# A change to a kernel

A Trainium2 kernel in Tile. Each change is traced through the code before it is run; then its result is given, and at the end why.

## The inputs

From the reference program:

~~~python
D_MODEL = 1024
BATCH = 1
SEQ = 2048
DEPTH = 1
D_MIX = D_MODEL
D_CONV = D_MIX // 2
CONV_GROUPS = 8
CONV_WIDTH = 3
D_DELTA = D_MIX - D_CONV
DN_HEADS = 4
DN_HEAD_DIM = D_DELTA // DN_HEADS
DN_CONV_WIDTH = 4
DN_CHUNK = 64
N_GROUPS = 4
EXPERTS_PER_GROUP = 8
N_EXPERTS = N_GROUPS * EXPERTS_PER_GROUP
TOP_K = 2
D_EXPERT = D_MODEL // 4
MOE_BLOCK = 128
LN_EPS = 1e-5
RMS_EPS = 1e-6
DEEP_ALPHA = (2 * DEPTH) ** 0.25
DEEP_BETA = (8 * DEPTH) ** -0.25
IN_SPLITS = [D_CONV, D_CONV, D_CONV, 3 * D_DELTA, D_DELTA, DN_HEADS, DN_HEADS]
D_IN = sum(IN_SPLITS)
kernel_name = "hymba_conv_gdn_hiermoe_deepnorm_adaln"
_drawn_inputs = setup_inputs
def setup_inputs(seed: int = 0) -> dict:
    key = jax.random.key(seed)
    ks = jax.random.split(key, 24)
    f32 = jnp.float32
    nrm = lambda k, shape, s: jax.random.normal(k, shape, f32) * s
    dt = jnp.exp(jax.random.uniform(ks[10], (DEPTH, DN_HEADS), f32, math.log(1e-3), math.log(1e-1)))
    return {
        "x": nrm(ks[0], (BATCH, SEQ, D_MODEL), 1.0),
        "c": nrm(ks[1], (BATCH, D_MODEL), 1.0),
        "w_ada": nrm(ks[2], (DEPTH, D_MODEL, 6 * D_MODEL), D_MODEL ** -0.5),
        "b_ada": nrm(ks[3], (DEPTH, 6 * D_MODEL), 0.01),
        "w_in": nrm(ks[4], (DEPTH, D_MODEL, D_IN), D_MODEL ** -0.5),
        "conv_w": nrm(ks[5], (DEPTH, CONV_WIDTH, D_CONV), CONV_WIDTH ** -0.5),
        "conv_norm_w": 1.0 + nrm(ks[6], (DEPTH, D_CONV), 0.01),
        "dn_conv_w": nrm(ks[7], (DEPTH, DN_CONV_WIDTH, 3 * D_DELTA), DN_CONV_WIDTH ** -0.5),
        "dn_A_log": jnp.log(jax.random.uniform(ks[8], (DEPTH, DN_HEADS), f32, 1.0, 16.0)),
        "dn_dt_bias": dt + jnp.log(-jnp.expm1(-dt)),
        "dn_norm_w": 1.0 + nrm(ks[9], (DEPTH, DN_HEAD_DIM), 0.01),
        "w_out": nrm(ks[11], (DEPTH, D_MIX, D_MODEL), D_MIX ** -0.5 * DEEP_BETA),
        "ln1_g": 1.0 + nrm(ks[12], (DEPTH, D_MODEL), 0.01),
        "ln1_b": nrm(ks[13], (DEPTH, D_MODEL), 0.01),
        "w_grp": nrm(ks[14], (DEPTH, D_MODEL, N_GROUPS), D_MODEL ** -0.5),
        "b_grp": nrm(ks[15], (DEPTH, N_GROUPS), 0.01),
        "w_exp": nrm(ks[16], (DEPTH, D_MODEL, N_EXPERTS), D_MODEL ** -0.5),
        "b_exp": nrm(ks[17], (DEPTH, N_EXPERTS), 0.01),
        "w_gate": nrm(ks[18], (DEPTH, N_EXPERTS, D_MODEL, D_EXPERT), D_MODEL ** -0.5),
        "w_up": nrm(ks[19], (DEPTH, N_EXPERTS, D_MODEL, D_EXPERT), D_MODEL ** -0.5),
        "w_down": nrm(ks[20], (DEPTH, N_EXPERTS, D_EXPERT, D_MODEL), D_EXPERT ** -0.5 * DEEP_BETA),
        "ln2_g": 1.0 + nrm(ks[21], (DEPTH, D_MODEL), 0.01),
        "ln2_b": nrm(ks[22], (DEPTH, D_MODEL), 0.01),
    }
def setup_inputs(seed=0):
    import zlib
    import numpy as np
    out = dict(_drawn_inputs(seed))
    spreads = {}
    factors = {'b_ada': 3.171,
     'conv_norm_w': 8.0,
     'dn_norm_w': 8.0,
     'ln1_g': 3.837,
     'ln1_b': 3.66,
     'b_grp': 33.462,
     'b_exp': 8.0,
     'ln2_g': 30.684,
     'ln2_b': 31.103}
    for name, (base, spread) in spreads.items():
        noise = np.random.default_rng([zlib.crc32(name.encode()), seed]).standard_normal(out[name].shape)
        drawn = base * np.exp(spread * noise) if base else spread * noise
        out[name] = __import__('jax').numpy.asarray(drawn.astype(out[name].dtype))
    for name, factor in factors.items():
        out[name] = (out[name] * factor).astype(out[name].dtype)
    return out
~~~

## The kernel

This version passes the check below. Parts that the changes do not touch are left out, as marked.

~~~python
from contextlib import ExitStack
import numpy as np
import concourse.bacc as bacc
import concourse.bass as bass
import concourse.tile as tile
from concourse import mybir
from concourse.bass_utils import run_bass_kernel_spmd
F32 = mybir.dt.float32
F32R = mybir.dt.float32r
I32 = mybir.dt.int32
U32 = mybir.dt.uint32
BF = mybir.dt.bfloat16
AF = mybir.ActivationFunctionType
OP = mybir.AluOpType
PSUM = bass.MemoryType.PSUM
DRAM = bass.MemoryType.DRAM
P = 128
D = 1024
SEQ = 2048
KD = D // P
# ... lines 21 to 39 left out
def dram(ap, offset, dims):
    return bass.AP(tensor=ap.tensor, offset=ap.offset + offset, ap=[list(d) for d in dims])
class Layer:
    def __init__(self, tc, ctx, I, out):
        self.tc, self.nc, self.I, self.out = tc, tc.nc, I, out
        self.ctx = ctx
        p = self.pool
        self.const = p(name="const", bufs=1)
# ... lines 48 to 64 stand in the diff
        self.mixc = p(name="mixc", bufs=1)
        self.small = p(name="small", bufs=4)
    def t16(self, shape, dt=F32, name="b16"):
        return self.big.tile(shape, dt, tag="b16", name=name)
    def t4(self, shape=(P, 1024), dt=F32, name="w4"):
        return self.wp.tile(list(shape), dt, tag="w4", name=name)
    def raw4(self, shape, name="raw"):
        return self.rawp.tile(list(shape), F32, tag="raw", name=name)
    def t2(self, shape=(P, 512), dt=F32, name="m2"):
        return self.mid.tile(list(shape), dt, tag="m2", name=name)
    def p2(self, shape=(P, 512), dt=F32, name="p2"):
        return self.pm.tile(list(shape), dt, tag="p2", name=name)
    def acc(self, name="acc"):
        return self.pacc.tile([P, 512], F32, tag="acc", name=name)
    def gps(self, name="gps"):
        return self.pgd.tile([P, 512], F32, tag="gps", name=name)
    def rsqrt(self, out, x, shape, tag="rs"):
        i = self.small.tile(list(shape), I32, tag=tag + "i", name="rsi")
        t = self.small.tile(list(shape), F32, tag=tag + "t", name="rst")
        for _ in self.newton(out, x, i, t):
            pass
    def newton(self, out, x, i, t):
# ... lines 87 to 91 left out
        for _ in range(3):
# ... lines 93 to 98 left out
    def consts(self):
        nc, c = self.nc, self.const
        mk = lambda n, s=(P, P), dt=F32: self.mixc.tile(list(s), dt, name=n)
        self.ident = c.tile([P, P], F32, name="ident")
        self.U = mk("U")
        self.ones = c.tile([P, P], F32, name="ones")
        bon = self.t2((P, P), name="bon")
# ... lines 106 to 109 left out
        nc.vector.memset(self.ones, 1.0)
        one = self.ones
        def sel(out, in_, pattern, op, base, cm):
            g.affine_select(out, in_, pattern=pattern, compare_op=op, fill=0.0, base=base, channel_multiplier=cm)
        sel(self.ident, one, [[1, P]], OP.is_equal, 0, -1)
        sel(self.U, one, [[1, P]], OP.is_ge, 0, -1)
        lst = self.t2((P, P), name="lst")
# ... lines 117 to 131 left out
    def columns(self, rows):
        nc = self.nc
        n = sum(k for _, _, k in rows)
        t = self.t2((P, P), name="rows_in")
        o = 0
        for ap, off, k in rows:
            self.load(t[o:o + k], dram(ap, off, [[P, k], [1, P]]))
            o += k
        ps = self.prt.tile([P, 512], F32, tag="rt", name="cols")
        nc.tensor.transpose(ps[:, 0:n], t[0:n], self.ident[0:n, 0:n])
        return ps
    def load_small(self):
        nc, I, c = self.nc, self.I, self.const
        ps = self.columns([(I["c"], 0, KD), (I["b_ada"], 0, 16)])
# ... lines 146 to 149 left out
    def load_small2(self):
        nc, I, c = self.nc, self.I, self.const
# ... lines 152 to 155 left out
        ps = self.columns([(I["dn_conv_w"], 0, 48), (I["conv_w"], 0, 12), (I["conv_norm_w"], 0, 4), (I["dn_norm_w"], 0, 1)])
# ... lines 157 to 161 left out
        self.ba_raw = self.mixc.tile([P, KD, 8], F32, name="ba_raw")
        self.load(self.ba_raw, dram(I["w_in"], 3584, [[3592, P], [P * 3592, KD], [1, 8]]))
        self.alog = c.tile([P, H], F32, name="alog")
        self.load(self.alog, dram(I["dn_A_log"], 0, [[0, P], [1, H]]))
        self.dtb = c.tile([P, H], F32, name="dtb")
        self.load(self.dtb, dram(I["dn_dt_bias"], 0, [[0, P], [1, H]]))
    def ada_load(self, p):
        w = {}
        for k in range(0, KD, 2):
            for sec in range(2):
                t = w[sec, k] = self.t2((P, 2, 256), name="ada_w")
                self.load(t, dram(self.I["w_ada"], k * P * 6144 + sec * D + p * 256, [[6144, P], [P * 6144, 2], [1, 256]]))
        return w
    def ada_part(self, p, w):
        nc, v = self.nc, self.nc.vector
        acc = self.xp.tile([P, 2, 256], F32, tag="x", name="ada_acc")
        for k in range(KD):
            sc = self.cact[:, k:k + 1]
            for sec in range(2):
                x = w[sec, k - k % 2][:, k % 2]
                if k == 0:
                    v.tensor_scalar(acc[:, sec], x, sc, None, op0=OP.mult)
                else:
                    v.scalar_tensor_tensor(acc[:, sec], x, sc, acc[:, sec], op0=OP.mult, op1=OP.add)
        ps = self.prt.tile([P, 512], F32, tag="rt", name="mod_ps")
        for j in range(4):
            nc.tensor.matmul(ps[:, j:j + 1], acc[:, j // 2, j % 2 * P:(j % 2 + 1) * P], self.ones[:, 0:1], start=True, stop=True)
# ... lines 189 to 192 left out
    def begin(self):
        nc = self.nc
        self.mod1 = self.const.tile([P, 16], F32, name="mod1")
        self.x0 = [self.t16([P, 4, D], name="x0") for _ in range(2)]
# ... lines 197 to 200 left out
        for p in range(4):
            for q in self.qs:
                if p == 0:
                    self.wq.append(self.load_w(self.wlist[q], keep=self.load))
                c = slice(p * 256, p * 256 + 256)
                self.load(self.x0[q][:, :, c], dram(self.I["x"], 4 * q * P * D + p * 256, [[D, P], [P * D, 4], [1, 256]]))
            if p == 2:
                self.load_small2()
            after = self.ada_load(p + 1) if p < 3 else None
            if p == 0:
                self.wq.append(self.load_w(self.wlist[2], keep=self.load))
                for w in self.wq:
                    for q in self.qs:
                        if len(self.begun) < BEGIN:
                            self.begun[id(w), q] = self.acc() if len(self.begun) < 3 else self.gps("acc2")
# ... lines 216 to 218 left out
            ada = after
# ... lines 220 to 226 left out
        for x in h:
            for _ in x:
                pass
        self.wq.append(self.load_w(self.wlist[3], keep=self.load))
    def product(self, ps, w, q, k):
        for n, (a, b) in enumerate(((w[0], self.hhi), (w[0], self.hlo), (w[1], self.hhi))):
            self.nc.tensor.matmul(ps, a[:, k, :], b[q][:, k, :], start=k + n == 0, stop=k == KD - 1 and n == 2)
    def ada_rest(self):
        nc, I = self.nc, self.I
        for sec in range(4):
            for n in range(2):
                c0 = 2048 + sec * D + n * 512
                acc = self.adp.tile([P, 512], F32, tag="acc", bufs=1, name="ada2_acc")
                for k in range(KD):
                    w = self.adp.tile([P, 512], F32, tag="w", name="ada2_w")
                    ld = nc.sync.dma_start(w, I["w_ada"][0, k * P:(k + 1) * P, c0:c0 + 512])
                    self.tc.keep_in_program_order(ld)
                    sc = self.cact[:, k:k + 1]
                    if k == 0:
                        nc.vector.tensor_scalar(acc, w, sc, None, op0=OP.mult)
                    else:
                        nc.vector.scalar_tensor_tensor(acc, w, sc, acc, op0=OP.mult, op1=OP.add)
                    yield
                yield
                b = self.adp.tile([1, 512], F32, tag="w", name="ada2_b")
                nc.sync.dma_start(b, dram(I["b_ada"], c0, [[1, 1], [1, 512]]))
                ps = self.gps("ada2_ps")
                nc.tensor.matmul(ps[0:1, :], self.ones[:, 0:1], acc, start=True, stop=True)
                nc.vector.tensor_tensor(b, ps[0:1, :], b, op=OP.add)
                nc.sync.dma_start(dram(self.d_mod, sec * D + n * 512, [[1, 1], [1, 512]]), b)
                yield
    def make_h(self, q):
# ... lines 259 to 263 left out
        for p in range(4):
            if first:
                x = self.x0[q][:, :, p * 256:p * 256 + 256]
            else:
                x = self.xp.tile([P, 4, 256], F32, tag="x", name="x_in")
                nc.sync.dma_start(x, dram(self.I["x"], 4 * q * P * D + p * 256, [[D, P], [P * D, 4], [1, 256]]))
            pt = []
            for d in range(2):
                ps = self.gps("xT") if first else self.acc("xT")
# ... lines 273 to 288 left out
    def load_w(self, c0, n=P, keep=None):
        nc = self.nc
        raw = self.raw4((P, KD, n))
# ... lines 292 to 295 left out
        (nc.vector if keep is None else nc.gpsimd).tensor_tensor(lo, raw, hi.bitcast(F32), op=OP.subtract)
# ... lines 297 to 304 left out
        ps = self.begun.pop((id(w), q), None)
# ... lines 306 to 315 left out
    def beta_weights(self):
        nc, c = self.nc, self.const
        raw = self.ba_raw
# ... lines 319 to 323 left out
    def beta_gate(self, half):
# ... lines 325 to 327 left out
        st = self.ba_st
# ... lines 329 to 375 left out
    def qkv_tile(self, j):
        nc = self.nc
        w = self.next_w(1536 + j * P)
        for q in self.qs:
            ps = yield from self.proj(w, q)
            st = self.stg.tile([P, 516], F32, tag="st", name="st4")
# ... lines 382 to 404 left out
    def conv_group(self, j):
# ... lines 406 to 409 left out
        for q in self.qs:
# ... lines 411 to 414 left out
            st = self.stg.tile([P, 516], F32, tag="st", name="st3")
# ... lines 416 to 517 left out
    def heads_of(self, src, ci):
        grp, c8 = divmod(ci, 8)
        return dram(src[grp], c8 * H * P * P, [[P, P], [P * P, H], [1, P]])
    def zero_blocks(self):
        nc = self.nc
        z = self.t2(name="zeros")
        nc.gpsimd.memset(z, 0.0)
        for t in self.d_T:
            self.tc.keep_in_program_order(
                nc.sync.dma_start(dram(t, 0, [[4096, P], [512, 8], [1, 512]]), z[:, None, :].to_broadcast([P, 8, 512])))
    def gdn_inv(self, grp):
        nc = self.nc
        Nd = self.invp.tile([P, 32, 32], F32, tag="inv", name="Nd")
        blocks = lambda t, d: dram(t[grp], d * 32 * (P + 1), [[P * P, 32], [P, 32], [1, 32]])
        for d in range(4):
            nc.sync.dma_start(Nd[32 * d:32 * d + 32], blocks(self.d_N, d))
        T = self.invp.tile([P, 32, 32], F32, tag="inv", name="Tinv")
# ... lines 535 to 537 left out
        tmp = self.t2((P, 256), name="tmpinv")
        for i in range(31, 0, -1):
            n = 32 - i
            a = Nd[:, 0:i, i:i + 1].to_broadcast([P, i, n])
            b = T[:, i:i + 1, i:32].to_broadcast([P, i, n])
# ... lines 543 to 548 left out
        for _ in range(3):
            yield
        blk = lambda t, d: t[32 * d:32 * d + 32]
        for sd, fields in enumerate((((Nd, 2), (T, 3), (Nd, 0), (T, 2)), ((Nd, 0), (T, 1), (Nd, 1), (T, 3)))):
            for f, (t, d) in enumerate(fields):
                nc.gpsimd.dma_start(dram(self.d_op[grp], sd * 32 * 4096 + f * 32, [[128, 32], [4096, 32], [1, 32]]), blk(t, d))
# ... lines 555 to 558 left out
        self.bdn, self.bdz = (self.invp.tile([P, 2, 4, P], F32, tag="inv", name=n) for n in ("bdn", "bdz"))
        for t in (self.bdn, self.bdz):
            nc.gpsimd.memset(t, 0.0)
    def gdn_merge(self, c0):
# ... lines 563 to 567 left out
        at = lambda t, gg, row, col, n: dram(t, (g0 + gg) * P * P + row * P + col, [[P, n], [2 * P * P, 4], [1, n]])
        n1, n2 = self.bdn[:, 0], self.bdn[:, 1]
        z1, z2 = self.bdz[:, 0], self.bdz[:, 1]
        op = self.t2((P, 4, 4, 32), name="inv_op")
        for o, gg, pr in quarter:
            nc.sync.dma_start(op[o:o + 32], dram(self.d_op[grp], (1 - pr) * 32 * 4096 + (g0 + gg) * 128, [[4096, 32], [256, 4], [1, 128]]))
# ... lines 574 to 579 left out
        xt = self.t2((P, 2, 4, 64), name="inv_xt")
# ... lines 581 to 592 left out
        t = self.t2((P, 2, 4, 32), name="inv_t")
# ... lines 594 to 619 left out
    def gdn_b(self, ci):
# ... lines 621 to 623 left out
        def ld(src, name):
            t = self.t2((P, H, P), name=name)
            nc.sync.dma_start(t, src[ci])
            return t
        T = self.t2((P, H, P), name="Tm")
# ... lines 629 to 678 left out
        sz = self.t2((P, H, P), name="szb")
        q, off = divmod(ci, 4)
        nc.sync.dma_start(sz, dram(self.szT[q], off * P, [[QW, P], [P * QW, H], [1, P]]))
        yield
        pT = self.gps("oT")
        for h in range(H):
            nc.tensor.transpose(pT[:, h * P:(h + 1) * P], o[:, h], self.ident)
        nc.vector.scalar_tensor_tensor(fl(sz), pT, self.dnw, fl(sz), op0=OP.mult, op1=OP.mult)
        nc.sync.dma_start(dram(self.yT[q], 4 * P * QW + off * P, [[QW, P], [P * QW, H], [1, P]]), sz)
        yield
    def scratch(self):
# ... lines 690 to 695 left out
        self.d_mod = mk("d_mod", (4, D))
# ... lines 697 to 702 left out
    def row(self, t, ap, off):
        return self.nc.sync.dma_start(t, dram(ap, off, [[0, P], [1, D]]))
    def mix_setup(self):
        nc, I = self.nc, self.I
        g, v = nc.gpsimd, nc.vector
        rows = self.t16([P, 4, D], name="rows")
        lg, lb, s2, h2 = (rows[:, i] for i in range(4))
# ... lines 710 to 715 stand in the diff
            v.scalar_tensor_tensor(s2, s2, 1.0, lg, op0=OP.add, op1=OP.mult)
            g.tensor_tensor(h2, h2, t, op=OP.add)
            self.nc.scalar.activation(lg, lg, AF.Copy, scale=ALPHA)
            self.nc.scalar.activation(lb, lb, AF.Copy, scale=ALPHA)
        return fold
    def load_wout(self):
        nc, I = self.nc, self.I
        g1 = self.xp.tile([P, D], F32, tag="x", name="gate1")
        self.row(g1, self.d_mod, 0)
        self.wo = []
        for n in range(2):
# ... lines 727 to 729 left out
            for k in range(0, KD, 2):
                r = self.raw4((P, 2, 512), name="wo_raw")
                nc.sync.dma_start(r, dram(I["w_out"], k * P * D + n * 512, [[D, P], [P * D, 2], [1, 512]]))
                nc.gpsimd.tensor_tensor(r, r, g1[:, None, c].to_broadcast([P, 2, 512]), op=OP.mult)
# ... lines 734 to 736 left out
            self.wo.append((hi, lo))
            while not self.second:
                yield
    def router_consts(self):
        nc, I, c = self.nc, self.I, self.mixc
        self.wr = c.tile([P, KD, 40], F32, name="wr")
        self.br = c.tile([P, 40], F32, name="br")
        nc.vector.memset(self.wr[:, :, 4:8], 0.0)
        nc.vector.memset(self.br[:, 4:8], -3.0e38)
        for a, n, w, b in ((0, 4, "w_grp", "b_grp"), (8, 32, "w_exp", "b_exp")):
            self.tc.keep_in_program_order(nc.sync.dma_start(self.wr[:, :, a:a + n], dram(I[w], 0, [[n, P], [n * P, KD], [1, n]])))
            self.tc.keep_in_program_order(nc.sync.dma_start(self.br[:, a:a + n], dram(I[b], 0, [[0, P], [1, n]])))
# ... lines 749 to 755 left out
        nc.gpsimd.affine_select(self.Us, self.ones, pattern=[[1, P]], compare_op=OP.is_gt, fill=0.0, base=0, channel_multiplier=-1)
# ... lines 757 to 759 left out
        b = self.t2((1, 2, 16), I32, name="bits_i")
# ... lines 761 to 764 left out
        self.entries = []
        e = self.t2((P, 512), I32, name="none")
        nc.gpsimd.memset(e, NONE)
        nc.sync.dma_start(dram(self.d_list, 0, [[2048, P], [512, 4], [1, 512]]), e[:, None, :].to_broadcast([P, 4, 512]))
    def mix_load(self, t):
        nc = self.nc
        q, off = divmod(t, 4)
        raw = self.raw4((P, KD, P), name="y_raw")
        nc.sync.dma_start(raw, dram(self.yT[q], off * P, [[QW, P], [P * QW, KD], [1, P]]))
        x = self.xp.tile([P, D], F32, tag="x", name="x_t")
        nc.sync.dma_start(x, self.I["x"][0, t * P:(t + 1) * P, :])
        hi = self.t4((P, KD, P), F32R, name="y_hi")
        nc.scalar.activation(hi, raw, AF.Copy)
        lo = self.t4((P, KD, P), F32R, name="y_lo")
        nc.vector.tensor_tensor(lo, raw, hi.bitcast(F32), op=OP.subtract)
        self.ready[t] = hi, lo, x
    def mix_tile(self, t):
# ... lines 782 to 786 left out
        slots = ((0, 7), (1, 3)) if t % 2 else ((1, 1), (1, 5)) if 0 < t < NT - 2 else ((0, 3), (0, 7), (1, 3))
        for n in range(2):
            ps = self.acc("mix")
# ... lines 790 to 795 left out
            self.mix_sum(t, n, ps, x)
# ... lines 797 to 802 left out
        self.finish_x(t, x)
        def logits():
            self.logits(t, h)
            self.finish(t, h)
        self.later.append(logits)
        if t % 2:
            self.later += [lambda: self.route(t - 1), lambda: self.rank(t - 1)]
        if t == 0:
            self.later.insert(0, self.router_bias)
    def mix_product(self, ps, hi, lo, n, k):
        for i, (a, b) in enumerate(((hi, 0), (hi, 1), (lo, 0))):
            self.nc.tensor.matmul(ps, a[:, k, :], self.wo[n][b][:, k, :], start=k + i == 0, stop=k == KD - 1 and i == 2)
    def stats(self, t):
        sm = lambda n, w=1: self.small.tile([P, w], F32, tag="n_" + n, bufs=2, name=n)
        self.st_ = sm("st", 2), sm("nm"), sm("ssq"), sm("ve"), sm("hv"), sm("t"), self.small.tile([P, 1], I32, tag="n_i", bufs=2, name="rsi")
    def mix_sum(self, t, n, ps, x):
        xs = x[:, n * 512:(n + 1) * 512]
        self.nc.vector.scalar_tensor_tensor(xs, xs, ALPHA, ps, op0=OP.mult, op1=OP.add, accum_out=self.st_[0][:, n:n + 1])
    def center(self, t, x, lo, h, parts=1):
        nc, v = self.nc, self.nc.vector
        st, nm, ssq = self.st_[:3]
        v.tensor_scalar(nm, st[:, 0:1], st[:, 1:2], -1.0 / D, op0=OP.add, op1=OP.mult)
# ... lines 825 to 828 left out
    def ln_root(self, t):
# ... lines 830 to 838 left out
        for _ in range(3):
            v.scalar_tensor_tensor(w, rs, hv, rs, op0=OP.mult, op1=OP.mult)
            v.scalar_tensor_tensor(rs, w, 1.5, rs, op0=OP.add, op1=OP.mult)
    def finish(self, t, h):
        self.nc.vector.scalar_tensor_tensor(h, h, self.roots[:, t:t + 1], self.B2, op0=OP.mult, op1=OP.add)
        self.nc.sync.dma_start(self.d_h2[t * P:(t + 1) * P, :], h)
    def finish_x(self, t, x):
        v = self.nc.vector
        v.scalar_tensor_tensor(x, x, self.means[t], self.Ga, op0=OP.add, op1=OP.mult)
        v.scalar_tensor_tensor(x, x, self.roots[:, t:t + 1], self.Ba, op0=OP.mult, op1=OP.add)
        self.nc.sync.dma_start(self.d_xa[t * P:(t + 1) * P, :], x)
    def last_tile(self):
        nc, v, t = self.nc, self.nc.vector, NT - 1
        hi, lo, x = self.ready.pop(t)
        x0, h0 = self.last
        assert not self.later
# ... lines 855 to 884 stand in the diff
        self.route(t, 1)
        self.rank_count(t, 1)
        self.rank_sums(1)
        self.rank_place(t, 1)
# ... lines 889 to 900 stand in the diff
        o = t % 2 * 40
        self.products_sum(self.pl[:, o:o + 40], self.products_turn(h))
    def products_turn(self, h):
        nc = self.nc
        hT = []
        for n in range(2):
            ps = self.acc("hT")
            for i in range(4):
                nc.tensor.transpose(ps[:, i * P:(i + 1) * P], h[:, (4 * n + i) * P:(4 * n + i + 1) * P], self.ident)
            s = self.p2(name="hTs")
            nc.scalar.activation(s, ps, AF.Copy)
            hT.append(s)
        return hT
    def products_sum(self, out, hT):
        for k in range(KD):
            self.nc.tensor.matmul(out, hT[k // 4][:, (k % 4) * P:(k % 4 + 1) * P], self.wr[:, k, :], start=k == 0, stop=k == KD - 1)
    def route(self, t, w=2):
        nc = self.nc
        v = nc.vector
        pl = self.pl
        X = mybir.AxisListType.X
        tl = lambda n, s, dt=F32: self.small.tile([P] + list(s), dt, tag="r_" + n, bufs=2 if n in ("ent", "pi", "ge", "d", "ew") else 1, name=n)
        sm = self.rs_ = lambda n, s, dt=F32: tl(n, (2,) + tuple(s[1:]), dt)[:, 0:w]
        lg = sm("lg", (2, 40))
        for j in range(w):
            v.scalar_tensor_tensor(lg[:, j], pl[:, 40 * j:40 * j + 40], self.roots[:, t + j:t + j + 1], self.br, op0=OP.mult, op1=OP.add)
# ... lines 927 to 938 left out
        v.tensor_tensor(oh, self.iota[:, None, 0:4].to_broadcast([P, w, 4]), gi[:, :, None].to_broadcast([P, w, 4]), op=OP.is_equal)
        t84 = sm("t84", (2, 8, 4))
        for j in range(w):
            v.tensor_tensor(t84[:, j], lg[:, j, 8:40].rearrange("p (g e) -> p e g", g=4), oh[:, j, None, :].to_broadcast([P, 8, 4]), op=OP.mult)
        el = sm("el", (2, 8))
        v.tensor_reduce(el, t84, axis=X, op=OP.add)
# ... lines 945 to 954 left out
        for j in range(w):
            nc.gpsimd.tensor_copy(ent[:, j, :, 0], self.tok[:, t + j, 0:1].to_broadcast([P, 2]))
# ... lines 957 to 963 left out
    def rank(self, t):
        self.rank_count(t)
        self.rank_sums()
        self.rank_place(t)
    def rank_count(self, t, w=2):
        v, sm = self.nc.vector, self.rs_
        ge = sm("ge", (2, 2))
        v.tensor_copy(ge, self.j8[:, :, 0:2])
        v.scalar_tensor_tensor(ge, ge, float(NG), self.gi[:, :, None].to_broadcast([P, w, 2]), op0=OP.mult, op1=OP.add)
        o = sm("o", (2, 2, 32))
        for j in range(w):
            v.tensor_tensor(o[:, j], self.iota[:, None, :].to_broadcast([P, 2, 32]), ge[:, j, :, None].to_broadcast([P, 2, 32]), op=OP.is_equal)
        ob = sm("ob", (2, 32), BF)
        v.tensor_tensor(ob, o[:, :, 0], o[:, :, 1], op=OP.add)
        self.picks = ge, o, ob
    def rank_sums(self, w=2):
        pr, ob, mm = self.pl[:, 128:224], self.picks[2], self.nc.tensor.matmul
        mm(pr[:, 0:32], self.Us, ob[:, 0], start=True, stop=True)
        if w == 2:
            mm(pr[:, 32:64], self.ob, ob[:, 0], start=True, stop=False)
            mm(pr[:, 32:64], self.Us, ob[:, 1], start=False, stop=True)
        mm(pr[:, 64:96], self.ob, ob[:, 0], start=True, stop=w == 1)
        if w == 2:
            mm(pr[:, 64:96], self.ob, ob[:, 1], start=False, stop=True)
    def rank_place(self, t, w=2):
        nc, v, sm, ent, pr = self.nc, self.nc.vector, self.rs_, self.ent, self.pl[:, 128:224]
        ge, o, ob = self.picks
        rk = sm("rk", (2, 32))
        v.tensor_tensor(rk, pr[:, 0:32 * w].rearrange("p (j c) -> p j c", j=w), self.base[:, None, :].to_broadcast([P, w, 32]), op=OP.add)
        v.tensor_tensor(self.base, self.base, pr[:, 64:96], op=OP.add)
        for j in range(w):
            v.tensor_tensor(o[:, j], o[:, j], rk[:, j, None, :].to_broadcast([P, 2, 32]), op=OP.mult)
        pos = sm("pos", (2, 2))
        v.tensor_reduce(pos, o, axis=mybir.AxisListType.X, op=OP.add)
        v.scalar_tensor_tensor(pos, ge, float(SEQ), pos, op0=OP.mult, op1=OP.add)
        pi = sm("pi", (2, 2), I32)
        self.chain.append(v.tensor_copy(pi, pos))
        for j in range(w):
            for k in range(2):
                i = nc.gpsimd.indirect_dma_start(out=self.d_list, out_offset=bass.IndirectOffsetOnAxis(ap=pi[:, j, k:k + 1], axis=0),
                                                 in_=ent[:, j, k, :], in_offset=None)
                self.apart(i, self.entries)
    def apart(self, i, others):
        for j in others:
            self.tc.declare_no_dep(i.ins, j.ins, reason="places of their own")
        others.append(i)
    def after(self, i, others):
        for j in others:
# ... lines 1012 to 1022 stand in the diff
        self.pk = p(name="pk", bufs=1, space=PSUM)
    def load_up(self, e):
# ... lines 1025 to 1031 stand in the diff
    def load_first(self):
        nc, I = self.nc, self.I
        self.w_up, self.w_dn, self.raw_up, self.raw_dn = {}, {}, {}, {}
        r = self.t16([P, KD, 512], name="gu_raw0")
        for i, w in enumerate(("w_gate", "w_up")):
            nc.sync.dma_start(r[:, :, i * DE:(i + 1) * DE], dram(I[w], 0, [[DE, P], [P * DE, KD], [1, DE]]))
        self.raw_up[0] = [r[:, k:k + 2] for k in range(0, KD, 2)]
        self.raw_up[1] = []
        for k in range(KD):
            r = self.t2((P, 1, 512), name="gu_raw1")
            for i, w in enumerate(("w_gate", "w_up")):
# ... lines 1043 to 1049 stand in the diff
        nc = self.nc
        hi = self.t16([P, KD, 512], F32R, name="gu_hi")
        lo = self.t16([P, KD, 512], F32R, name="gu_lo")
        self.w_up[e] = hi, lo
        raw = self.raw_up.pop(e)
        n = KD // len(raw)
        for k, r in enumerate(raw):
# ... lines 1057 to 1068 left out
    def gather(self, idx, hr):
        return self.nc.gpsimd.indirect_dma_start(out=hr, out_offset=None, in_=self.d_h2,
                                                 in_offset=bass.IndirectOffsetOnAxis(ap=idx[:, 0:1], axis=0),
                                                 bounds_check=SEQ - 1, oob_is_err=False)
    def blank(self, t):
        self.nc.scalar.activation(t, self.ones[:, None, :].to_broadcast([P, KD, P]), AF.Copy, scale=0.0)
    def turn(self, hr):
        for k in range(KD):
            self.nc.tensor.transpose(self.pTs[k // 4][:, k % 4], hr[:, k * P:(k + 1) * P], self.ident)
# ... lines 1078 to 1095 left out
    def hidden(self, ps, idx):
        nc = self.nc
        h = self.hp.tile([P, DE], F32, tag="hid", name="hid", bufs=2)
# ... lines 1099 to 1104 left out
    def hidden_turn(self, h):
        for k in range(2):
            self.nc.tensor.transpose(self.phs[:, k], h[:, k * P:(k + 1) * P], self.ident)
    def hidden_turned(self):
        nc, ps = self.nc, self.phs
# ... lines 1110 to 1112 left out
        nc.vector.tensor_tensor(lo, ps, hi.bitcast(F32), op=OP.subtract)
# ... lines 1114 to 1129 left out
    def scatter(self, y, idx, e=None):
        i = self.nc.gpsimd.indirect_dma_start(out=self.d_xa, out_offset=bass.IndirectOffsetOnAxis(ap=idx[:, 0:1], axis=0),
                                              in_=y, in_offset=None, bounds_check=SEQ - 1, oob_is_err=False, compute_op=OP.add)
        if e is not None:
# ... lines 1134 to 1136 left out
            self.scatters.append((e, i))
    def moe(self):
        nc, tc, mc = self.nc, self.tc, self.mc
        E = mybir.EngineType
# ... lines 1141 to 1145 left out
        nc.vector.tensor_reduce(sets, two, axis=mybir.AxisListType.X, op=OP.add)
# ... lines 1147 to 1149 left out
        def when(e, engines, work):
            if not 0 <= e < NE:
                return
            if engines not in masks:
                masks[engines] = [nc.values_load(mask[0:1, i:i + 1], engines=engines, min_val=0, max_val=(1 << 16) - 1,
                                                 skip_runtime_bounds_check_because="a sum of bits") for i in range(2)]
            with tc.If((masks[engines][e // 16] & (1 << e % 16)) > 0):
                work()
        PE, AV, DVE, POOL = (E.PE,), (E.Activation, E.DVE), (E.DVE,), (E.Pool,)
# ... lines 1159 to 1164 left out
        hr = [self.hrp.tile([P, D], F32, tag="hr", name="hr") for _ in range(2)]
        for t in hr + second:
            self.blank(t)
        idx = []
        for j in range(2):
            t = mc.tile([P, NE, 4], I32, name=f"idx{j}")
            idx.append(t)
# ... lines 1172 to 1181 stand in the diff
        pd = lambda e, j: [pds[(4 * e + 2 * j + n) % 3] for n in range(2)]
        def fetch(e, j):
            rows[e, j] = r = second[e % 2] if j else hr[e] if e < 2 else self.hrp.tile([P, D], F32, tag="hr", name="hr")
# ... lines 1185 to 1191 stand in the diff
            entries(j, 6, NE, self.entries + first)
        self.after(self.row(self.gate2, self.d_mod, 3 * D), first)
        self.load_up(3)
        def turned(e, j):
            xT[e, j] = self.turned(self.pTs)
        def act(e, j):
# ... lines 1198 to 1208 left out
        when(0, PE, lambda: turn(0, 1))
        when(0, AV, lambda: turned(0, 1))
        last = NE - 1
        for e in range(NE):
# ... lines 1213 to 1216 left out
            if e + 2 < NE:
                self.load_down(e + 2)
            if e + 4 < NE:
                self.load_up(e + 4)
# ... lines 1221 to 1224 left out
            if e < last:
                gate_up(e, 0)
                for _ in range(3):
# ... lines 1228 to 1233 left out
                when(e - 1, PE, lambda: self.hidden_turn(hid[e - 1, 1]))
                when(e - 1, AV, lambda: cols(e - 1, 1))
                for _ in su:
                    pass
# ... lines 1238 to 1241 left out
                when(e, PE, lambda: gate_up(e, 1))
                when(e, AV, lambda: act(e, 1))
                when(e - 1, PE, lambda: down(e - 1, 1))
                when(e - 1, DVE, lambda: out(e - 1, 1))
                when(e + 1, PE, lambda: turn(e + 1, 1))
# ... lines 1247 to 1249 left out
            for _ in sd:
                pass
            self.tail_rows()
            when(e - 1, PE, lambda: self.hidden_turn(hid[e - 1, 1]))
            when(e - 1, AV, lambda: cols(e - 1, 1))
            when(e, PE, lambda: gate_up(e, 1))
# ... lines 1256 to 1261 left out
            when(e - 1, PE, lambda: down(e - 1, 1))
            when(e - 1, DVE, lambda: out(e - 1, 1))
            when(e - 1, POOL, lambda: store(e - 1, 1))
            when(e, PE, lambda: self.hidden_turn(hid[e, 1]))
# ... lines 1266 to 1268 left out
            when(e, PE, lambda: down(e, 1))
            when(e, DVE, lambda: out(e, 1))
# ... lines 1271 to 1275 left out
    def overflow_plan(self):
        nc, mc = self.nc, self.mc
        v = nc.vector
        X = mybir.AxisListType.X
# ... lines 1280 to 1292 left out
        v.tensor_tensor(mt, self.base[:, :, None].to_broadcast([P, 32, 14]),
                        thr[:, None, :].to_broadcast([P, 32, 14]), op=OP.is_gt)
        yield
        v.tensor_reduce(ov, mt, axis=X, op=OP.add)
# ... lines 1297 to 1306 left out
        for n in range(2):
            c = slice(16 * n, 16 * n + 16)
            v.tensor_tensor(me, a[:, None, :].to_broadcast([P, 16, 32]), io[:, c, None].to_broadcast([P, 16, 32]), op=OP.is_le)
            yield
            v.tensor_reduce(eb[:, c], me, axis=X, op=OP.add)
            yield
            v.tensor_tensor(me, me, ov[:, None, :].to_broadcast([P, 16, 32]), op=OP.mult)
            yield
            v.tensor_reduce(pb[:, c], me, axis=X, op=OP.add)
# ... lines 1316 to 1330 left out
    def overflow(self):
        nc, tc, mc = self.nc, self.tc, self.mc
        most = mc.tile([1, 1], F32, name="most")
        nc.vector.tensor_reduce(most, self.base[0:1, :], axis=mybir.AxisListType.X, op=OP.max)
        some = mc.tile([1, 1], I32, name="some")
        nc.vector.tensor_scalar(some, most, 2.0 * P, None, op0=OP.is_gt)
        n = nc.values_load(some[0:1, 0:1], min_val=0, max_val=1)
        with tc.For_i(0, n, 1):
            for _ in self.overflow_plan():
                pass
            self.overflow_blocks()
    def overflow_blocks(self):
        nc, tc, I, g = self.nc, self.tc, self.I, self.nc.gpsimd
        n = nc.values_load(self.nov[0:1, 0:1], min_val=0, max_val=32)
        def rows(out, src, idx):
            g.indirect_dma_start(out=out, out_offset=None, in_=src, in_offset=bass.IndirectOffsetOnAxis(ap=idx, axis=0))
        with tc.For_i(0, n, 1):
            it = self.hp.tile([P, 2, KD], I32, tag="ovi", name="ovi", bufs=1)
            g.tensor_tensor(it[:, 0], self.koff, self.plan[:, 1, 0:1].to_broadcast([P, KD]), op=OP.add)
# ... lines 1350 to 1357 stand in the diff
            for k in range(2):
                rows(raw[2][:, k], dram(I["w_down"], 0, [[D, NE * DE], [1, D]]), it[:, 1, k:k + 1])
            self.raw_up["ov"], self.raw_dn["ov"] = [r[:, k:k + 2] for r in raw[:2] for k in (0, 2)], raw[2]
            for parts in (self.split_up("ov"), self.split_down("ov")):
                for _ in parts:
                    pass
            hr = self.yp.tile([P, D], F32, tag="y", name="ov_hr")
            self.blank(hr)
            self.gather(ent, hr)
            self.gate_up(self.turned(self.turn(hr)), self.w_up["ov"], self.pgs[0])
            hT = self.hidden_T(self.hidden(self.pgs[0], ent))
            self.down(hT, self.w_dn["ov"], self.pds[0:2])
            self.scatter(self.put(self.pds[0:2]), ent)
            t = self.hp.tile([P, 3, 32], I32, tag="ovs", name="ovs", bufs=1)
# ... lines 1372 to 1378 stand in the diff
    def tail(self):
        nc = self.nc
        g, b = self.g2b2
        v, act = nc.vector, nc.scalar
        junk, stats = (self.hrp.tile([P, D], F32, tag="hr", name=n) for n in ("junk", "stats"))
# ... lines 1384 to 1387 left out
        for i in range(NT // 4):
            x = self.t16([P, 4, D], name="tail_x")
            for j in range(4):
                t = 4 * i + j
                nc.sync.dma_start(x[:, j], self.d_xa[t * P:(t + 1) * P])
                xs.append(x[:, j])
        t, cols = 0, self.pgs[0]
        for n, nv in TAIL:
            f = stats[:, 64 * len(groups):64 * len(groups) + 64]
            c = cols[:, 16 * len(groups):16 * len(groups) + 16]
            groups.append((t, n, nv, f[:, 0:24].rearrange("p (i c k) -> p i c k", i=2, c=2),
# ... lines 1399 to 1401 left out
        def sums(p):
            for t, n, nv, st, mv, sm, sq, nm, nb, rs, ve, hv, w in groups[p:p + 1]:
                for i in range(nv, n):
                    act.activation(junk, xs[t + i], AF.Identity, accum_out=sm[:, i:i + 1])
        def squares(p):
            for t, n, nv, st, mv, sm, sq, nm, nb, rs, ve, hv, w in groups[p:p + 1]:
# ... lines 1408 to 1411 left out
        def moments(p):
            for t, n, nv, st, mv, sm, sq, nm, nb, rs, ve, hv, w in groups[p:p + 1]:
                for i in range(nv):
                    for c in range(2):
                        v.bn_stats(st[:, i, c], xs[t + i][:, c * 512:c * 512 + 512])
                        yield
                    v.bn_aggr(mv[:, i], st[:, i])
                v.tensor_scalar(nm[:, 0:nv], mv[:, 0:nv, 0], -1.0, None, op0=OP.mult)
                v.tensor_scalar(ve[:, 0:nv], mv[:, 0:nv, 1], LN_EPS, None, op0=OP.add)
        def scales(p):
            for t, n, nv, st, mv, sm, sq, nm, nb, rs, ve, hv, w in groups[p:p + 1]:
# ... lines 1423 to 1441 left out
        def normal(p):
            t, n, nv, st, mv, sm, sq, nm, nb, rs, ve, hv, w_ = groups[p]
            for i in range(n):
                act.activation(xs[t + i][:, TS:], xs[t + i][:, TS:], AF.Identity, scale=rs[:, i:i + 1], bias=nb[:, i:i + 1])
        def affine(p):
            t, n, nv, st, mv, sm, sq, nm, nb, rs, ve, hv, w_ = groups[p]
            for i in range(t, t + n):
# ... lines 1449 to 1453 left out
                nc.sync.dma_start(dram(self.out, i * P * D, [[D, P], [1, D]]), x)
        def run(*works):
            for w in works:
                for _ in w:
                    pass
# ... lines 1459 to 1464 left out
        for p in range(len(groups)):
# ... lines 1466 to 1470 left out
            for big, k in ((moments(p + 2), 2), (affine(p), 1 if p + 2 < len(groups) else 2)):
                for _ in big:
                    for _ in range(k):
                        next(small, None)
            run(small)
    def main(self):
        self.begin()
        for half in range(2):
# ... lines 1479 to 1493 left out
            self.sides.append([self.gdn(half), RA if half == 0 else RB])
            for j in range(4):
                if half == 0 and j == 1:
                    self.sides.append([self.ada_rest(), ADA])
                yield from self.z_tile(j)
            for j in range(4):
                if j == 2 and half == 0:
                    self.sides.append([self.make_h(2), MH2])
                n = 0
                for _ in self.conv_group(j):
                    n += 1
                    if half == 0 and (j, n) == (3, 13):
                        self.sides.append([self.make_h(3), MH3])
                    if half == 1 and (j, n) == (3, 1):
                        self.sides.append([self.load_wout(), WO])
# ... lines 1509 to 1518 left out
        for t in range(NT):
            while self.gdn_done <= min(t + 1, NT - 1):
                self.step(self.sides[0])
            if t == NT - 4:
                self.load_first()
            if t < NT - 1:
# ... lines 1525 to 1533 stand in the diff
            yield from self.gdn_a(c0 + c)
        yield from self.gdn_inv(half)
        yield from self.gdn_merge(c0)
        for c in range(c0, c0 + 8):
            yield from self.gdn_b(c)
# ... lines 1539 to 1546 left out
    def drive(self):
        self.sides, self.later, self.gdn_done = [], [], 0
        for _ in self.main():
            for x in list(self.sides):
                x.append(x.pop() if len(x) > 2 else 0.0)
                x[2] += x[1]
                while x[2] >= 1 and x in self.sides:
                    x[2] -= 1
                    self.step(x)
        while self.sides:
            self.step(self.sides[0])
# ... lines 1558 to 1563 stand in the diff
            self.load_small()
            self.gdn_consts()
            self.hhi, self.hlo, self.wq, cols = {}, {}, [], []
            for j in range(4):
                cols += [1536 + (4 + j) * P, 1536 + j * P, 1536 + (8 + j) * P]
            cols += [3072 + j * P for j in range(4)]
            for j in range(4):
# ... lines 1571 to 1577 stand in the diff
                self.moe()
            with self.tc.manual_schedule(engines={mybir.EngineType.SP}):
                self.tail()
def build(tc, I, out):
    with ExitStack() as ctx:
        Layer(tc, ctx, I, out).run()
def kernel(**inputs):
    nc = bacc.Bacc("TRN2", target_bir_lowering=False, num_devices=1)
    arrays, I = {}, {}
    for name, a in inputs.items():
        a = np.ascontiguousarray(a)
        arrays[f"in_{name}_dram"] = a
        I[name] = nc.dram_tensor(f"in_{name}_dram", a.shape, mybir.dt.from_np(a.dtype), kind="ExternalInput").ap()
    out = nc.dram_tensor("out_0_dram", (1, SEQ, D), F32, kind="ExternalOutput").ap()
    with tile.TileContext(nc) as tc:
        build(tc, I, out)
    r = run_bass_kernel_spmd(nc, [arrays], core_ids=[0])
    return r.results[0]["out_0_dram"]
~~~

## The check

Each version is built for the chip and then run in the instruction-level simulator with its race detector on. The run must end, and the outputs must be finite and agree with the reference within bounds. A version can fail by a data race, a semaphore race, a deadlock, NaN or inf, wrong values, a read of memory that it has not written, or a refusal by the build. The simulator fills memory that was never written with NaN and refuses most reads of bytes that still belong to an earlier tile. Tile gives a tile its slot at its first write; tiles of one tag take their slots in the order in which the code first writes them, while other ready work may be reordered; a deadlock over slots is found when the kernel is built.

## Change 1, to the kernel above

~~~diff
--- before.py
+++ after.py
@@ -48,17 +48,19 @@
         self.dr = p(name="dr", bufs=1, space=DRAM)
         self.big = p(name="big", bufs=6)
     def pool(self, stack=None, **k):
-        return (stack or self.ctx).enter_context(self.tc.tile_pool(**k))
+        return (stack or self.ctx).enter_context(self.tc.tile_pool(reuse_waits="tile", **k))
     def mixer_pools(self, st):
         p = lambda **k: self.pool(st, **k)
         self.pacc = p(name="pacc", bufs=3, space=PSUM)
         self.pgd = p(name="pgd", bufs=4, space=PSUM)
         self.prt = p(name="prt", bufs=1, space=PSUM)
-        self.adp = p(name="adp", bufs=2)
-        self.stg = p(name="stg", bufs=2)
-        self.invp = p(name="invp", bufs=2)
+        self.early = ExitStack()
+        q = lambda **k: self.pool(self.early, side="right", **k)
+        self.adp = q(name="adp", bufs=2)
+        self.stg = q(name="stg", bufs=2)
+        self.invp = q(name="invp", bufs=2)
+        self.rawp = q(name="rawp", bufs=2)
         self.wp = p(name="wp", bufs=6)
-        self.rawp = p(name="rawp", bufs=2)
         self.xp = p(name="xp", bufs=2)
         self.mid = p(name="mid", bufs=11)
         self.pm = p(name="pm", bufs=6)
@@ -710,6 +712,9 @@
         for t, ap, off in ((lg, I["ln1_g"], 0), (lb, I["ln1_b"], 0), (s2, self.d_mod, 2 * D), (h2, self.d_mod, D)):
             self.row(t, ap, off)
         self.Ga, self.Ba, self.G2, self.B2 = lg, lb, s2, h2
+        self.b2_rows = self.t2((P, P), name="b2_rows")
+        for i, (ap, off) in enumerate(((self.d_mod, D), (self.d_mod, 2 * D), (I["ln1_b"], 0))):
+            nc.sync.dma_start(self.b2_rows[KD * i:KD * i + KD], dram(ap, off, [[P, KD], [1, P]]))
         def fold():
             t = self.raw4((P, D), name="rowt")
             v.scalar_tensor_tensor(t, s2, 1.0, lb, op0=OP.add, op1=OP.mult)
@@ -855,30 +860,35 @@
         self.stats(t)
         ps = [self.acc("mix")]
         mix = lambda n, a, b: [self.mix_product(ps[n], hi, lo, n, k) for k in range(a, b)]
-        mix(0, 0, 1)
+        self.load_down(0)
+        self.load_up(2)
+        mix(0, 0, 4)
         turned = self.products_turn(h0)
-        mix(0, 1, 6)
+        mix(0, 4, KD)
         self.pl = self.prt.tile([P, 512], F32, tag="rt", name="lg")
         self.products_sum(self.pl[:, 0:40], turned)
-        mix(0, 6, KD)
-        self.finish(t - 1, h0)
-        self.route(t - 1, 1)
-        self.rank_count(t - 1, 1)
-        self.mix_sum(t, 0, ps[0], x)
-        ps.append(self.acc("mix"))
-        mix(1, 0, 6)
-        self.rank_sums(1)
-        mix(1, 6, KD)
         whi, wlo = self.t16([P, KD, 512], F32R, name="gu_hi"), self.t16([P, KD, 512], F32R, name="gu_lo")
         self.w_up[0] = whi, wlo
         raw = self.raw_up.pop(0)
-        for k in range(0, KD, 2):
+        def high(k):
             nc.scalar.activation(whi[:, k:k + 2], raw[k // 2], AF.Copy)
-        self.rank_place(t - 1, 1)
+        self.finish(t - 1, h0)
+        self.mix_sum(t, 0, ps[0], x)
+        self.finish_x(t - 1, x0)
+        high(0)
+        high(2)
+        self.route(t - 1, 1)
+        self.rank_count(t - 1, 1)
+        high(4)
+        high(6)
+        ps.append(self.acc("mix"))
+        mix(1, 0, KD)
+        self.rank_sums(1)
         self.mix_sum(t, 1, ps[1], x)
         h = self.t4(name="h2")
         self.center(t, x, lo, h, 2)
         turned = self.products_turn(h)
+        self.rank_place(t - 1, 1)
         self.ln_root(t)
         self.pl = self.prt.tile([P, 512], F32, tag="rt", name="lg")
         self.products_sum(self.pl[:, 0:40], turned)
@@ -889,12 +899,20 @@
         self.finish(t, h)
         for k in range(0, KD, 2):
             v.tensor_tensor(wlo[:, k:k + 2], raw[k // 2], whi[:, k:k + 2].bitcast(F32), op=OP.subtract)
-        self.finish_x(t - 1, x0)
         self.finish_x(t, x)
     def router_bias(self):
+        nc, v = self.nc, self.nc.vector
         pl = self.prt.tile([P, 512], F32, tag="rt", name="lgb")
-        self.products_sum(pl[:, 0:40], self.products_turn(self.B2))
-        self.nc.vector.tensor_tensor(self.br, self.br, pl[:, 0:40], op=OP.add)
+        nc.tensor.transpose(pl[:, 0:24], self.b2_rows[0:24], self.ident[0:24, 0:24])
+        c = self.t2((P, 512), name="b2_cols")
+        v.tensor_copy(c[:, 0:24], pl[:, 0:24])
+        b2, prod = c[:, 0:KD], c[:, 64:384].rearrange("p (c k) -> p c k", c=40)
+        v.scalar_tensor_tensor(c[:, 8:16], c[:, 8:16], 1.0, c[:, 16:24], op0=OP.add, op1=OP.mult)
+        v.tensor_tensor(b2, b2, c[:, 8:16], op=OP.add)
+        v.tensor_tensor(prod, self.wr.rearrange("p k c -> p c k"), b2[:, None, :].to_broadcast([P, 40, KD]), op=OP.mult)
+        v.tensor_reduce(c[:, 384:424], prod, axis=mybir.AxisListType.X, op=OP.add)
+        nc.tensor.matmul(pl[:, 64:104], self.ones, c[:, 384:424], start=True, stop=True)
+        v.tensor_tensor(self.br, self.br, pl[:, 64:104], op=OP.add)
     def logits(self, t, h):
         if t % 2 == 0:
             self.pl = self.prt.tile([P, 512], F32, tag="rt", name="lg")
@@ -1012,11 +1030,11 @@
             self.tc.add_manual_dep(i.ins, j.ins.name, mybir.DependencyInfo(mybir.DependencyClass.Sync, mybir.DependencyReason.DATA))
     def moe_pools(self, st):
         p = lambda **k: self.pool(st, **k)
-        self.hrp = p(name="hrp", bufs=2)
-        self.rawp = p(name="raw8", bufs=6)
+        self.raws.append(p(name="raw8b", bufs=3))
         self.yp = p(name="yp", bufs=3)
         self.xtp = p(name="xtp", bufs=2)
         self.hp = p(name="hp", bufs=3)
+        self.hrp = p(name="hrp", bufs=2)
         self.mc = p(name="mc", bufs=1)
         self.small = p(name="small2", bufs=2)
         self.ph = p(name="ph", bufs=1, space=PSUM)
@@ -1025,7 +1043,7 @@
         nc, I = self.nc, self.I
         self.raw_up[e] = raw = []
         for k in range(0, KD, 4):
-            r = self.rawp.tile([P, 4, 512], F32, tag="raw", name="gu_raw")
+            r = self.raws[e % 2].tile([P, 4, 512], F32, tag="raw", name="gu_raw")
             for i, w in enumerate(("w_gate", "w_up")):
                 nc.sync.dma_start(r[:, :, i * DE:(i + 1) * DE], dram(I[w], (expert(e) * D + k * P) * DE, [[DE, P], [P * DE, 4], [1, DE]]))
             raw += [r[:, 0:2], r[:, 2:4]]
@@ -1043,7 +1061,7 @@
                 nc.sync.dma_start(r[:, 0, i * DE:(i + 1) * DE], dram(I[w], (expert(1) * D + k * P) * DE, [[DE, P], [1, DE]]))
             self.raw_up[1].append(r)
     def load_down(self, e):
-        r = self.rawp.tile([P, 2, D], F32, tag="raw", name="dn_raw")
+        r = self.raws[e % 2].tile([P, 2, D], F32, tag="raw", name="dn_raw")
         self.raw_dn[e] = r
         return self.nc.sync.dma_start(r, dram(self.I["w_down"], expert(e) * DE * D, [[D, P], [P * D, 2], [1, D]]))
     def split_up(self, e):
@@ -1172,10 +1190,9 @@
         def entries(j, a, b, deps):
             i = nc.sync.dma_start(idx[j][:, a:b], dram(self.d_list, a * SEQ * 4 + j * P * 4, [[4, P], [SEQ * 4, b - a], [1, 4]]))
             self.after(i, deps)
-        self.load_down(0)
-        for j in range(2):
-            entries(j, 0, 6, self.entries)
-        self.load_up(2)
+        entries(0, 0, 2, self.entries)
+        entries(0, 2, 6, self.entries)
+        entries(1, 0, 6, self.entries)
         self.load_down(1)
         at = lambda e, j: idx[j][:, e, :]
         rows, xT, hid, hT, y = {}, {}, {}, {}, {}
@@ -1185,7 +1202,7 @@
             return self.gather(at(e, j), r)
         first = [fetch(e, 0) for e in range(2)]
         for i in self.split_up(1):
-            self.after(i, self.entries[-1:])
+            pass
         for e in range(2):
             when(e, POOL, lambda: fetch(e, 1))
         for j in range(2):
@@ -1350,8 +1367,8 @@
             g.tensor_tensor(it[:, 1], self.koff, self.plan[:, 2, 0:1].to_broadcast([P, KD]), op=OP.add)
             ent = self.hp.tile([P, 4], I32, tag="ove", name="ove", bufs=1)
             rows(ent, self.d_list, self.plan[:, 0, 0:1])
-            raw = [self.rawp.tile([P, 4, 512], F32, tag="raw", name="ov_gu") for _ in range(2)]
-            raw.append(self.rawp.tile([P, 2, D], F32, tag="raw", name="ov_dn"))
+            raw = [self.raws[0].tile([P, 4, 512], F32, tag="raw", name="ov_gu") for _ in range(2)]
+            raw.append(self.raws[0].tile([P, 2, D], F32, tag="raw", name="ov_dn"))
             for k in range(KD):
                 for i, src in enumerate(("w_gate", "w_up")):
                     rows(raw[k // 4][:, k % 4, i * DE:(i + 1) * DE], dram(I[src], 0, [[DE, NE * D], [1, DE]]), it[:, 0, k:k + 1])
@@ -1372,7 +1389,7 @@
             g.tensor_copy(t, self.plan)
             g.tensor_copy(self.plan[:, :, 0:31], t[:, :, 1:32])
     def tail_rows(self):
-        gb = self.rawp.tile([P, 2, D], F32, tag="raw", name="ln2")
+        gb = self.raws[0].tile([P, 2, D], F32, tag="raw", name="ln2")
         self.g2b2 = gb[:, 0], gb[:, 1]
         for t, n in zip(self.g2b2, ("ln2_g", "ln2_b")):
             self.row(t, self.I[n], 0)
@@ -1525,9 +1542,10 @@
                 yield from self.mix_tile(t)
         while self.sides:
             self.step(self.sides[0])
+        self.early.close()
+        self.raws = [self.pool(self.late, name="raw8a", bufs=3, side="right")]
         E = mybir.EngineType
-        with self.tc.manual_schedule(engines={E.PE, E.Activation, E.DVE, E.SP}):
-            self.last_tile()
+        self.last_tile()
     def gdn(self, half):
         c0 = 8 * half
         for c in range(8):
@@ -1558,6 +1576,7 @@
     def run(self):
         self.second, self.ready = False, {}
         self.scratch()
+        self.late = ExitStack()
         with ExitStack() as st:
             self.mixer_pools(st)
             self.consts()
@@ -1571,7 +1590,7 @@
                 cols += [512 + j * P, 1024 + j * P, j * P]
             self.wlist = cols * 2
             self.drive()
-        with ExitStack() as st:
+        with self.late as st:
             self.moe_pools(st)
             E = mybir.EngineType
             with self.tc.manual_schedule(engines={E.PE, E.Activation, E.DVE, E.Pool, E.SP}):
~~~

### Trace

1. The hunks, in order.
- `pool` passes `reuse_waits="tile"`. `adp`, `stg`, `invp` and `rawp` go to `self.early`, `side="right"`.
- `mix_setup` adds `b2_rows`, one m2 tile of 512 bytes per partition, filled by three DMAs.
- `last_tile` reorders the mix products, `high`, `finish_x(t-1)` and `rank_place(t-1)`, and takes `load_down(0)` and `load_up(2)`.
- `router_bias` replaces eight transposes and eight matmuls with a column computation.
- `raw8` (6 slots) becomes `raws[0]` (right) and `raws[1]` (left), 3 slots each. `hrp` moves.
- `moe` splits the `entries` loads and drops the extra dependency on `split_up(1)`.
- `overflow_blocks` and `tail_rows` use `raws[0]`.
- `main` closes `early`, opens `raw8a` in `self.late`, and runs `last_tile` without `manual_schedule`.

2. Does `raw8a` fit where the right-hand pools stood? `adp` holds acc 2048 + w 2*2048 = 6144 bytes; `stg` 2*2080 = 4160 (2064 padded to a multiple of 32); `invp` 2*4096 = 8192; `rawp` 2*4096 = 8192. The sum is 26688. `raw8a` takes 3*4*512*4 = 24576, so it fits even with the left side unchanged. In the MoE phase 24576 + 24576 equals the old 6*8192, so that total does not grow.

3. Is an early pool used after `self.early.close()`? The line before it is `while self.sides: self.step(self.sides[0])`, so `ada_rest`, `gdn` and `load_wout` are exhausted. `last_tile` pops `hi, lo, x` from `self.ready`, so `mix_load` has already issued, and the printed part of `last_tile` takes no tile of `adp`, `stg`, `invp` or `rawp`. Issued readers of the old bytes remain ordered by Tile's reuse tracking. The call that runs `fold` (it uses `raw4`) is left out; its results `Ga` and `Ba` are needed by `finish_x` of tile 0, so it precedes.

4. Are `raws`, `raw_up` and `raw_dn` present when `last_tile` calls the loads? `self.raws = [...]` stands just above the call, and `load_first` at `t == NT - 4` makes both dicts. `load_down(0)` takes one slot and `load_up(2)` two: all three slots of `raws[0]`. `moe_pools` then appends `raws[1]` before `load_down(1)` and `load_up(3)`, which fill its three.

5. Later trips of the two rings. At e=0 `load_down(2)` needs the slot of dn0 and `load_up(4)` those of up2. At e=1 dn3 follows dn1 and up5 follows up3. At a middle e=14, dn16 follows dn14 and up18 follows up16. The old six-slot order dn0, up2, up2, dn1, up3, up3 rotated the same way. The last even loads are up30 and dn30, both consumed by the work of expert 30, so `gb` at e=31 finds a slot.

6. Does `gb` starve the overflow path? `gb` lives until `tail`, and `overflow_blocks` wants `raw[0]`, `raw[1]`, `raw[2]`, four tiles in a three-slot pool if the overflow call follows `tail_rows`; the call line is left out. The third tile's first write, `rows(raw[2][:, k], ...)` on Pool, would wait for the release of `raw[0]`. That release needs the reads of `split_up("ov")`, later in code, but they depend on `raw[0]` and `raw[1]` only. If they run on ScalarE and VectorE, as the printed twin in `last_tile` does (`nc.scalar.activation(whi...)`, `v.tensor_tensor(wlo...)`), those queues advance while Pool waits. The engine lines of `split_up` are left out; a Pool instruction there would stand behind the blocked gather and close a cycle. The printed lines do not show one. This stays the main doubt.

7. PSUM slots in `last_tile`. `acc` has 3: ps[0], then the two tiles of `products_turn(h0)`, freed by their `hTs` copies; ps[1] follows, then two for `h`. Each wait is on a reader earlier in code. `prt` has one slot: `pl` of t-1 is last read by `rank_place(t - 1, 1)`, which moved but still stands before the new `self.pl`. Its `rs_`, `ent` and `picks` are still those of t-1, since `route(t, 1)` comes later.

8. `whi` is now written before mix(1). Is a 16 KiB slot free? Live then, by what is visible, are `rows`, `gu_raw0` and the `wo` pieces (perhaps four, which would make six). But `mix(0, 4, KD)` is wholly issued before `high(0)`, so both pieces of `wo[0]` have their last reader earlier and release for `whi` and `wlo`. No wait on mix(1) arises.

9. `finish_x(t-1, x0)` moved up. `means[t-1]` is in a two-slot tag and `stats(t)` takes the other; moving the read up shortens its life. `finish(t-1, h0)` still follows `products_turn(h0)`, so the transposes see the unscaled value, with the write-after-read tracked by Tile.

10. Without `manual_schedule`, may ready work cross? Tile's access tracking covers every SBUF and PSUM tile here, and same-bank accesses of two engines are serialised. The list scatters are exempted only from each other by `apart`; `entries(...)` still calls `self.after(i, deps)` with all of `self.entries`.

11. `router_bias` values. Row k of `b2_rows` is `d_mod[D + k*128 + p]`, rows 8–15 are at 2*D, rows 16–23 are `ln1_b`. `fold` forms h2 + (1+s2)*lb; the new lines form c[0:8] + (1+c[8:16])*c[16:24], identical, and from unscaled `ln1_b`. `wr[p,k,c]` pairs with `b2[p,k]`; `prod` is 64:384 = 320 = 40*8. The reduction gives [P,40], and the matmul with `ones` sums partitions into every row. Columns 4–7 add zero.

12. Legality and order there. The transpose writes fp32 to `pl[:, 0:24]` from 24 partitions with `ident[0:24, 0:24]`, the form `columns` uses. `start=True` clears bits, not data, per the Trainium skill's PSUM page, and nothing accumulates in that bank. Each VectorE instruction has at most one PSUM input. The matmul depends on `c`, hence on the copy out of 0:24. All 24 rows read are written by DMA.

13. `b2_rows` holds one of 11 m2 slots until `router_bias`, which tile 0 queues and tile 1 runs, while `gdn_b` runs; the number of its live tiles is partly hidden. The eight `gu_raw1` tiles come only at NT-4, after release.

14. The dropped `self.after(i, self.entries[-1:])`: `split_up(1)` reads `gu_raw1` and writes t16 tiles, none of which the list scatter touches; it carried order, not data. The split `entries(0, 0, 2)` and `(0, 2, 6)` write disjoint columns covering the old range.

15. Weighing: no race, bad value or unwritten read follows from the printed lines. The riskiest new access is the third overflow tile in `raws[0]` beside `gb`, eased by the reads of `raw[0]` not needing `raw[2]`; a build-time slot deadlock there is the chief alternative. A pass is forecast.

Verdict before the run: it passes the check (chance of passing: 69 in 100).

### Result

The version deadlocked.

~~~text
DeadlockException: Deadlock detected!
Tile ov_gu_17818 (needed by I-17724, BassTileLoopBlock from kernel.py::1355) is waiting for a slot of tag 'raw' of pool 'raw8a' (bufs=3); only 1 of that tag's slots is held (by ln2_17517), but this control-flow block can't start until as many are free as its body uses.
If the tiles on a line above must be live at the same time, raise bufs= for their tag or give some of them another tag.
  line 1611, in kernel: with tile.TileContext(nc) as tc:
~~~

## Trying a fix

Step 6 counted the four tiles. `ov_gu_17818` waits; `ln2_17517` holds 1 of 3 slots of `raw8a`, yet the loop block must find 3 free before it starts, so releases inside its body cannot help. `self.raws[0]` in `overflow_blocks` is at fault; `self.raws[1]` offers three slots without `ln2`.

~~~diff
--- before.py
+++ after.py
@@ -1368,6 +1368,6 @@
             ent = self.hp.tile([P, 4], I32, tag="ove", name="ove", bufs=1)
             rows(ent, self.d_list, self.plan[:, 0, 0:1])
-            raw = [self.raws[0].tile([P, 4, 512], F32, tag="raw", name="ov_gu") for _ in range(2)]
-            raw.append(self.raws[0].tile([P, 2, D], F32, tag="raw", name="ov_dn"))
+            raw = [self.raws[1].tile([P, 4, 512], F32, tag="raw", name="ov_gu") for _ in range(2)]
+            raw.append(self.raws[1].tile([P, 2, D], F32, tag="raw", name="ov_dn"))
             for k in range(KD):
                 for i, src in enumerate(("w_gate", "w_up")):
~~~

The last odd loads, up31 and dn31, are split before the overflow work, so all 3 slots of `raws[1]` can be free when the block starts, and `ln2` stays alone in `raws[0]` until `tail`. No space total changes. The remaining risk is a fault that the build error hid, such as a race or a wrong value from the reordered `last_tile` or the new `router_bias`; the trace found none. Chance of passing: 84 in 100.

The patched version passed the check.

The run confirms that three slots of `raws[1]` suffice and the check found no second fault behind the deadlock; the patched version was not run on a chip. The patch cures the fault for the check. It gives up no part of the change, but the overflow block now waits on the readers of expert 31's raw tiles. That these are split earlier in code rests on left-out lines.

## Why change 1 failed

A control-flow block can't start until as many slots are free as its body uses; this rule comes from the message. A holder that is released only by code behind the loop therefore counts in full: `self.g2b2` keeps `gb` alive until `tail` reads `g, b = self.g2b2`. Before the change one `raw8` pool of six slots served both, and one plus three fitted.

On a chip. The build stops while the instructions are being ordered, so no program exists and nothing reaches a chip.

The trace in hindsight. Step 6 made the deciding sum, "four tiles in a three-slot pool", but then let the third tile wait inside the body: "The third tile's first write ... would wait for the release of `raw[0]`". That looked only at slots granted tile by tile within a loop body, without checking what must be free before the block starts. Step 15 kept that easing and forecast a pass.

The three allocations stand in two nested loops, both printed as `with tc.For_i(0, n, 1)`; by the line numbers of the diff, the block at line 1355 is the outer one, in `overflow`. These loops were the sign that the block's own demand had to be met first. The order of reads inside the body, which step 6 examined, could not lower that demand.

Step 5 was right that `gb` finds a slot, but it did not count the overflow tiles that come while `gb` is still held. It placed `gb` behind the even loads, which leaves `raws[1]` without that long-lived tile; the patched version puts the overflow tiles there.

To carry over. When one pool is split in two, add up for each tag of each half every tile live across a loop block that the body does not itself use, plus all slots that the block's body uses, and compare with the new `bufs`. By this message the block starts only when the slots that its body has still to take are free, so a tile of that tag written before the loop and released only by code that has to come after the loop must be counted as held.
